# A change to a kernel

A Trainium2 kernel in Tile. Each change is traced through the code before it is run; then its result is given, and at the end why.

## The inputs

From the reference program:

~~~python
D_MODEL = 1024
BATCH = 1
SEQ = 512
DEPTH = 2
GRID_W = 64
CTX_LEN = 256
N_BRANCH = 3
N_MOD = 6
ATTN_HEADS = D_MODEL // 256
ATTN_HD = 64
ATTN_VD = 2 * ATTN_HD
ATTN_W = ATTN_HEADS * ATTN_VD
QBLOCK = 128
ROPE_BASE = 10000.0
ROPE_AXIS_DIM = ATTN_HD // 2
ROPE_FREQS = ROPE_AXIS_DIM // 2
LAMBDA_INIT_BASE = 0.8
LAMBDA_INIT_AMP = 0.6
LAMBDA_INIT_RATE = 0.3
POOL_WINDOWS = (2, 4, 8, 16)
POOL_GROUPS = len(POOL_WINDOWS)
POOL_W = D_MODEL // 2
POOL_GC = POOL_W // POOL_GROUPS
HYENA_W = D_MODEL // 2
HYENA_ORDER = 2
HYENA_SHORT = 3
HYENA_BANDS = 16
HYENA_EMB = 2 * HYENA_BANDS + 1
HYENA_FFN = 64
HYENA_FAST_DECAY = 0.3
HYENA_SLOW_DECAY = 1.5
HYENA_TARGET = 1e-2
FFN_HIDDEN = -(-(8 * D_MODEL) // (3 * 256)) * 256
Q0 = 0
K0 = Q0 + ATTN_W
V0 = K0 + ATTN_W
P0 = V0 + ATTN_W
H0 = P0 + POOL_W
G0 = H0 + (HYENA_ORDER + 1) * HYENA_W
IN_W = G0 + N_BRANCH * D_MODEL
EPS = 1e-6
kernel_name = 'hybrid_diffattn_pool_hyena_dit'
~~~

The reference program's inputs, by name, type and shape:

~~~text
x: float32 [1, 512, 1024]
c: float32 [1, 1024]
ctx: float32 [1, 256, 1024]
c_ctx: float32 [1024]
w_mod: float32 [2, 1024, 6144]
b_mod: float32 [2, 6144]
norm1_g: float32 [2, 1024]
norm2_g: float32 [2, 1024]
w_in: float32 [2, 1024, 6656]
lam_qk: float32 [2, 4, 64]
subln_g: float32 [2, 128]
w_attn_o: float32 [2, 512, 1024]
w_pool: float32 [2, 4, 128, 128]
pool_scale: float32 [2, 512]
w_pool_o: float32 [2, 512, 1024]
w_short: float32 [2, 3, 1536]
b_short: float32 [2, 1536]
hf_w1: float32 [2, 33, 64]
hf_b1: float32 [2, 64]
hf_freq1: float32 [2, 64]
hf_w2: float32 [2, 64, 64]
hf_b2: float32 [2, 64]
hf_freq2: float32 [2, 64]
hf_w3: float32 [2, 64, 2048]
hy_bias: float32 [2, 2, 512]
w_hy_o: float32 [2, 512, 1024]
w_out: float32 [2, 1024, 1024]
w_ffn_in: float32 [2, 1024, 5632]
w_ffn_out: float32 [2, 2816, 1024]
final_g: float32 [1024]
~~~

## The kernel

This version passes the check below. Parts that the changes do not touch are left out, as marked.

~~~python
import math
from contextlib import ExitStack
import numpy as np
import concourse.bass as bass
import concourse.tile as tile
from concourse import mybir
from concourse._compat import with_exitstack
F32 = mybir.dt.float32
F32R = mybir.dt.float32r
AF = mybir.ActivationFunctionType
ALU = mybir.AluOpType
AX = mybir.AxisListType
P = 128
D = 1024
L = 512
C = 256
T = L + C
KD = 8
FH = 22
HEADS = 4
EPS = 1e-6
WIN = (2, 4, 8, 16)
PADC = 8
MAGIC = 12582912.0
INV2PI = 0.15915494309189535
PI_LO = 3.1415925
C1 = 6.28125
C2 = 0.0019340515136718750
C3 = 1.2556660135463881e-06
R_N1, R_N2, R_BM, R_SUB, R_PS, R_WS, R_BS, R_HF = 0, 8, 16, 64, 65, 69, 105, 117
NCOL = 121
FFN_PARTS = (8, 7, 7)
GF = ((1, 1, 1, 4), (2, 2, 2, 4))
def constants():
    f = np.float32
    c = {}
    c["ident"] = np.eye(P, dtype=f)
    w = 2.0 * np.pi * (np.arange(P) + 0.5) / 256.0
    s = np.arange(P)
    ang = s[:, None] * w[None, :]
    c["dft"] = np.stack([np.cos(ang), -np.sin(ang)], 1).astype(f)
    ang = w[:, None] * (s[None, :] + 128)
    c["idft"] = np.stack([np.cos(ang) / 128.0, -np.sin(ang) / 128.0], 1).astype(f)
    sg = np.where(s % 2 == 0, 1.0, -1.0)
# ... lines 45 to 57 left out
    mx = math.log(1e-2) / 0.3
# ... lines 59 to 92 left out
def layouts(inp):
# ... lines 94 to 97 left out
    cols = np.empty((2, P, NCOL), np.float32)
# ... lines 99 to 106 left out
    d["cols"] = cols
    def tiles(w, n):
        k, m = w.shape[1] // P, w.shape[2] // n
        return np.ascontiguousarray(w.reshape(-1, k, P, m, n).transpose(0, 3, 2, 1, 4)).reshape(-1, m, P, k * n)
    d["w_mod_first"] = tiles(inp["w_mod"][0:1, :, 0:2 * D], P)
    d["w_in"] = tiles(inp["w_in"], P)
    d["w_out"] = tiles(inp["w_out"], P)
    d["w_ffn_in"] = tiles(inp["w_ffn_in"], P)
    d["w_ffn_out"] = tiles(inp["w_ffn_out"], P)
    for n in ("w_attn_o", "w_pool_o", "w_hy_o"):
        d[n] = tiles(inp[n], 2 * P)
    for n in ("w_mod", "lam_qk", "w_pool", "hf_w1", "hf_w2", "hf_w3", "hy_bias", "final_g"):
        d[n] = np.ascontiguousarray(inp[n])
    return d
@with_exitstack
def build(ctx: ExitStack, tc: tile.TileContext, io: dict, out: bass.AP, dbg=None):
    nc = tc.nc
    V, A, PE, SP = nc.vector, nc.scalar, nc.tensor, nc.sync
    cst = ctx.enter_context(tc.tile_pool(name="cst", bufs=1))
    sm = ctx.enter_context(tc.tile_pool(name="sm", bufs=4))
    wp = ctx.enter_context(tc.tile_pool(name="wp", bufs=2))
    keep = ctx.enter_context(tc.tile_pool(name="keep", bufs=1))
    dr = ctx.enter_context(tc.tile_pool(name="dr", bufs=1, space=bass.MemoryType.DRAM))
    uid = [0]
    def nm(s):
        uid[0] += 1
        return f"{s}{uid[0]}"
    ph = {}
    def phase(name, **tags):
        st = ExitStack()
        ph["pool"] = st.enter_context(tc.tile_pool(name=name, bufs=1, reuse_waits="tile"))
        ph["tags"] = tags
        return st
    def PT(tag, n, shape, dt=F32):
        size, cnt = ph["tags"][tag]
        assert int(np.prod(shape[1:])) * 4 <= size, (tag, n, shape)
        return ph["pool"].tile(shape, dt, tag=tag, name=nm(n), bufs=cnt)
    def TA(n, dt=F32R, shape=None):
        return keep.tile(shape or [P, T], dt, tag="a", name=nm(n), bufs=16)
    def TH(n, dt=F32):
        return keep.tile([P, T], dt, tag="h", name=nm(n), bufs=8)
    def TP(n, dt=F32, shape=None):
        return PT("p", n, shape or [P, min(ph["tags"]["p"][0] // 4, T)], dt)
    def TB(n, dt=F32, shape=None):
        return PT("b", n, shape or [P, 512], dt)
    def SM(n, w, bufs=4):
        return sm.tile([P, w], F32, tag=f"sm{w}x{bufs}", name=nm(n), bufs=bufs)
    def CT(n, shape, dt=F32):
        return cst.tile(shape, dt, tag=n, name=n)
    ps = {}
    def open_psum(layer):
        st = ExitStack()
        ps["pool"] = st.enter_context(tc.tile_pool(name=f"ps{layer}", bufs=4, space=bass.MemoryType.PSUM))
        ps["layer"] = layer
        return st
    def PX(n="x"):
        return ps["pool"].tile([P, 512], F32, tag="x", name=nm(n), bufs=4)
    LAT, CTX = (0, L), (L, C)
    HALF = ((0, 256), (256, 256))
    class Acc:
        def __init__(self, rng):
            self.rng = rng
            if ps["layer"] == 0:
                t = ps["pool"].tile([P, 1024], F32, tag="d", name=nm("d"), bufs=2)
# ... lines 171 to 173 left out
            else:
                t = ps["pool"].tile([P, 512], F32, tag="d", name=nm("d"), bufs=4)
                self.aps = [t[:, c:c + n] if c < L else PX("dx")[:, 0:n] for c, n in rng]
                self.whole = [(a, c, n) for a, (c, n) in zip(self.aps, rng)]
        def segs(self):
            return [(a, c, n) for a, (c, n) in zip(self.aps, self.rng)]
        def pieces(self):
            return self.whole
    def split_to(hi, lo, src):
        A.copy(hi, src)
        V.tensor_tensor(out=lo, in0=src, in1=hi.bitcast(F32), op=ALU.subtract)
    def units(src, K, mts, xs, rng, evict):
        per = 2 if K <= 4 else 1
        def step(m):
            n = K * per * P
            raw = wp.tile([P, 1024], F32, tag="wr", name=nm("wr"), bufs=3)
            SP.dma_start(out=raw[:, 0:n], in_=src(m))
            wh = wp.tile([P, 1024], F32R, tag="wh", name=nm("wh"), bufs=2)
            wl = wp.tile([P, 1024], F32R, tag="wl", name=nm("wl"), bufs=2)
            with tc.high_priority(offset=3000):
                split_to(wh[:, 0:n], wl[:, 0:n], raw[:, 0:n])
            x = xs() if callable(xs) else xs
            for j in range(per):
                acc = Acc(rng)
                for k in range(K):
                    for pi, (w, xi) in enumerate(((wh, 0), (wh, 1), (wl, 0))):
                        c0 = (k * per + j) * P
                        for o, c, nn in acc.segs():
                            PE.matmul(o, w[:, c0:c0 + P], x[k][xi][:, c:c + nn],
                                      start=(k == 0 and pi == 0), stop=(k == K - 1 and pi == 2))
                evict(m + j, acc)
        return [lambda m=m: step(m) for m in mts]
    def rstd(src, n, inv_n, name):
        t = SM(name + "t", n)
        V.tensor_scalar(out=t[:], in0=src, scalar1=inv_n, scalar2=EPS, op0=ALU.mult, op1=ALU.add)
# ... lines 209 to 213 left out
        V.tensor_tensor(out=q[:], in0=r[:], in1=r[:], op=ALU.mult)
        V.tensor_tensor(out=q[:], in0=q[:], in1=t[:], op=ALU.mult)
        V.tensor_scalar(out=q[:], in0=q[:], scalar1=-0.5, scalar2=1.5, op0=ALU.mult, op1=ALU.add)
        r2 = SM(name + "z", n)
        V.tensor_tensor(out=r2[:], in0=r[:], in1=q[:], op=ALU.mult)
# ... lines 219 to 227 left out
    def sumsq_add(st, hk, c0, n):
        cs = slice(c0, c0 + n)
        if c0 not in st:
            st[c0] = keep.tile([P, L], F32, tag="ssq", name=nm("ssq"), bufs=2)
            A.activation(st[c0][:, 0:n], hk[:, cs], AF.Square)
        else:
            sq = TB("sq")
            A.activation(sq[:, 0:n], hk[:, cs], AF.Square)
            V.tensor_tensor(out=st[c0][:, 0:n], in0=st[c0][:, 0:n], in1=sq[:, 0:n], op=ALU.add)
    def stats(src, n):
        o = PX("st")
        for j in range(n):
            PE.matmul(o[:, j:j + 1], src[:, j * P:(j + 1) * P], ones[:, 0:1], start=True, stop=True)
        return o[:, 0:n]
    def norm_range(hs, st, rng, g, sh, a):
        c0, n = rng
        s = 0 if c0 < L else 1
        r = rstd(stats(st[c0], n // P), n // P, 1.0 / D, "n")
        b = spread(r, 0, n // P)
        cs = slice(c0, c0 + n)
        for k in range(KD):
            if len(a) <= k:
                a.append((TA("ah"), TA("al")))
            hi, lo = a[k]
            t = TB("nt")
            V.scalar_tensor_tensor(out=t[:, 0:n], in0=hs[k][:, cs], scalar=g[s][:, k:k + 1], in1=b,
                                   op0=ALU.mult, op1=ALU.mult)
            A.activation(hi[:, cs], t[:, 0:n], AF.Identity, bias=sh[s][:, k:k + 1])
            V.scalar_tensor_tensor(out=lo[:, cs], in0=t[:, 0:n], scalar=sh[s][:, k:k + 1],
                                   in1=hi[:, cs].bitcast(F32), op0=ALU.add, op1=ALU.subtract)
    cols = [CT(f"cols{l}", [P, NCOL]) for l in range(2)]
    mods = [CT(f"mod{l}", [P, 48, 2]) for l in range(2)]
    cact = CT("cact", [P, 8, 2])
    def mod_first(n, tag):
        o = PX("mo")
        ov = o[:, 0:16].rearrange("p (m v) -> p m v", v=2)
        for m in range(8):
            src = io["w_mod_first"][0, n * 8 + m]
            if tag == "a":
                hv = [TA("wm", F32, [P, 512]) for _ in range(2)]
                for h in range(2):
                    SP.dma_start(out=hv[h][:], in_=src[:, h * 512:(h + 1) * 512])
                raw = [hv[k // 4][:, (k % 4) * P:(k % 4 + 1) * P] for k in range(8)]
            else:
                t = PT(tag, "wm", [P, 1024])
                SP.dma_start(out=t[:], in_=src)
                raw = [t[:, k * P:(k + 1) * P] for k in range(8)]
            for k in range(8):
                PE.matmul(ov[:, m, :], raw[k], cact[:, k, :], start=(k == 0), stop=(k == 7))
        for v in range(2):
            V.tensor_tensor(out=mods[0][:, n * 8:n * 8 + 8, v], in0=ov[:, :, v],
                            in1=cols[0][:, R_BM + n * 8:R_BM + n * 8 + 8], op=ALU.add)
    def mod_steps(l, n, nv):
        for hf in range(2):
            acc = [TB("ma") for _ in range(nv)]
            for k in range(8):
                raw = TB("mr")
                SP.dma_start(out=raw[:], in_=io["w_mod"][l][k * P:(k + 1) * P,
                                                           n * 1024 + hf * 512:n * 1024 + (hf + 1) * 512])
                for v in range(nv):
                    sc = cact[:, k, v:v + 1]
                    if k == 0:
                        V.tensor_scalar(out=acc[v][:], in0=raw[:], scalar1=sc, scalar2=None, op0=ALU.mult)
                    else:
                        V.scalar_tensor_tensor(out=acc[v][:], in0=raw[:], scalar=sc, in1=acc[v][:],
                                               op0=ALU.mult, op1=ALU.add)
                if k < 7:
                    yield False
            o = PX("mo")
            for v in range(nv):
                for m in range(4):
                    PE.matmul(o[:, v * 4 + m:v * 4 + m + 1], acc[v][:, m * P:(m + 1) * P], ones[:, 0:1],
                              start=True, stop=True)
            m0 = n * 8 + hf * 4
            for v in range(nv):
                V.tensor_tensor(out=mods[l][:, m0:m0 + 4, v], in0=o[:, v * 4:v * 4 + 4],
                                in1=cols[l][:, R_BM + m0:R_BM + m0 + 4], op=ALU.add)
            yield True
    background = []
    whole = [True]
    def pump(n=1):
        while n and background:
            try:
                whole[0] = next(background[0])
                n -= 1
            except StopIteration:
                background.pop(0)
    def settle():
        while not whole[0]:
            pump()
    def finish():
        while background:
            pump()
    def norm_cols(l, which, nv):
        sc = 1 if which == 0 else 4
        r = R_N1 if which == 0 else R_N2
        g, sh = [], []
        for v in range(nv):
            t = CT(f"g{l}{which}{v}", [P, 8])
            V.scalar_tensor_tensor(out=t[:], in0=mods[l][:, sc * 8:sc * 8 + 8, v], scalar=1.0,
                                   in1=cols[l][:, r:r + 8], op0=ALU.add, op1=ALU.mult)
            s = CT(f"s{l}{which}{v}", [P, 8])
            V.tensor_copy(s[:], mods[l][:, (sc - 1) * 8:sc * 8, v])
            g.append(t)
            sh.append(s)
        return g, sh
    HY0 = dict(fm=(3072, 4), mh=(3072, 2), b=(2048, 10), y=(4096, 4), w=(4096, 1), u=(6144, 2),
               kl=(14336, 1), kc=(6144, 1))
    HY1 = dict(fm=(2048, 4), mh=(2048, 2), b=(2048, 9), y=(4096, 4), w=(4096, 1), u=(6144, 2), kl=(14336, 2))
    psum = open_psum(0)
    pst = phase("hyena0", **HY0)
    SP.dma_start(out=cact[:], in_=io["cc"])
    SP.dma_start(out=cols[0][:], in_=io["cols"][0])
    ident = CT("ident", [P, P])
    SP.dma_start(out=ident[:], in_=io["ident"])
    ones = CT("ones", [P, P])
    V.memset(ones[:], 1.0)
    hs = [TH("h") for _ in range(KD)]
    for k in range(KD):
        SP.dma_start(out=hs[k][:], in_=io["ht"][k])
    A.activation(cact[:], cact[:], AF.Silu)
    mod_first(1, "a")
    dft = TB("dftraw")
    SP.dma_start(out=dft[:, 0:256], in_=io["dft"].rearrange("p r f -> p (r f)"))
    idft = CT("idft", [P, 2, P])
    SP.dma_start(out=idft[:], in_=io["idft"])
    sgn = CT("sgn", [P, 2])
    SP.dma_start(out=sgn[:], in_=io["sgn"])
    st = {}
    for k in range(KD):
        for c0, n in (LAT, CTX):
            sumsq_add(st, hs[k], c0, n)
    dfth, dftl, idfth, idftl = (CT(n, [P, 2, P], F32R) for n in ("dfth", "dftl", "idfth", "idftl"))
    split_to(dfth[:].rearrange("p r f -> p (r f)"), dftl[:].rearrange("p r f -> p (r f)"), dft[:, 0:256])
    split_to(idfth[:], idftl[:], idft[:])
    def sin_of(dst, src, b, f, n):
        w = src.shape[1]
        x, t = TB("sx")[:, 0:w], TB("sn")[:, 0:w]
        V.tensor_scalar(out=x, in0=src, scalar1=b, scalar2=f, op0=ALU.add, op1=ALU.mult)
        V.tensor_scalar(out=t, in0=x, scalar1=INV2PI, scalar2=MAGIC, op0=ALU.mult, op1=ALU.add)
        V.tensor_scalar(out=t, in0=t, scalar1=-MAGIC, scalar2=None, op0=ALU.add)
        for cc in (C1, C2, C3):
            V.scalar_tensor_tensor(out=x, in0=t, scalar=-cc, in1=x, op0=ALU.mult, op1=ALU.add)
        V.tensor_scalar(out=x, in0=x, scalar1=PI_LO, scalar2=-PI_LO, op0=ALU.min, op1=ALU.max)
        A.activation(dst, x, AF.Sin)
    def filter_mlp(l):
        W = T if l == 0 else L
        rng = [LAT, CTX] if l == 0 else [LAT]
        z = [PT("fm", "z", [P, W]) for _ in range(2)]
        for d in range(2):
            SP.dma_start(out=z[d][0:33, 0:W], in_=io["zt"][:, d, 0:W])
        w12 = TB("w12", shape=[P, 2, 64])
        SP.dma_start(out=w12[0:33, 0, :], in_=io["hf_w1"][l])
        SP.dma_start(out=w12[0:64, 1, :], in_=io["hf_w2"][l])
        SP.dma_start(out=w12[64:128, 1, :], in_=io["hf_w2"][l])
        cl = cols[l]
        acc = Acc(rng)
        for d in range(2):
            for o, c0, nn in acc.segs():
                PE.matmul(o[64 * d:64 * d + 64, :], w12[0:33, 0, :], z[d][0:33, c0:c0 + nn], start=True, stop=True)
        h1 = PT("fm", "fh1", [P, W])
        for i, (o, c0, nn) in enumerate(acc.segs()):
            sin_of(h1[:, c0:c0 + nn], o, cl[:, R_HF:R_HF + 1], cl[:, R_HF + 1:R_HF + 2], i)
        acc = Acc(rng)
        for d in range(2):
            rs = slice(64 * d, 64 * d + 64)
            for o, c0, nn in acc.segs():
                PE.matmul(o[rs, :], w12[rs, 1, :], h1[rs, c0:c0 + nn], start=True, stop=True)
        h2 = PT("fm", "fh2", [P, W])
        for i, (o, c0, nn) in enumerate(acc.segs()):
            sin_of(h2[:, c0:c0 + nn], o, cl[:, R_HF + 2:R_HF + 3], cl[:, R_HF + 3:R_HF + 4], i)
        hh, hl = PT("mh", "fhh", [P, W], F32R), PT("mh", "fhl", [P, W], F32R)
        split_to(hh[:, 0:W], hl[:, 0:W], h2[:, 0:W])
        raw = PT("y", "w3", [P, 2, 512])
        for d in range(2):
            SP.dma_start(out=raw[64 * d:64 * d + 64].rearrange("p o c -> p (o c)"),
                         in_=io["hf_w3"][l][:, d * 1024:(d + 1) * 1024])
        w3 = PT("w", "w3", [P, 2, 512])
        V.tensor_copy(w3[:], raw[:])
        return hh, hl, w3
    def w3_cols(mlp, cg):
        w = TB("w3s", F32R, [P, 2, 2, P])
        src = mlp[2][:, :, cg * P:(cg + 1) * P]
        A.copy(w[:, 0], src)
        V.tensor_tensor(out=w[:, 1], in0=src, in1=w[:, 0].bitcast(F32), op=ALU.subtract)
        return w
    def filters(l, mlp, cg, lat):
        hh, hl, _ = mlp
# ... lines 416 to 421 left out
        K = PT("kl" if lat else "kc", "K", [P, 2, nd, 2, P])
        acc = TB("fa", shape=[P, 2, 2, P])
        af = acc[:].rearrange("p b o c -> p (b o c)")
        pairs = [-4, -2, 2, 0] if lat else [-2, 0]
        G = {}
# ... lines 427 to 435 left out
        SP.dma_start(out=brow[:, 0, :].rearrange("q (o c) -> q o c", o=2), in_=io["hy_bias"][l:l + 1, :, cc])
# ... lines 437 to 519 left out
    class Conv:
        def __init__(self, l, mlp, cg, lat):
            self.l, self.mlp, self.cg, self.lat = l, mlp, cg, lat
            self.nb = 4 if lat else 2
            self.w = self.nb * P
            self.base = 0 if lat else L
            self.ready = False
        def filt(self):
            if not self.ready:
                self.K, self.rinv = filters(self.l, self.mlp, self.cg, self.lat)
                self.ready = True
        def start(self, v, x1, x2):
            nb, w = self.nb, self.w
            self.x2 = x2
            dg = TB("dgr", shape=[P, P])
            V.tensor_scalar(out=dg[:], in0=ident[:], scalar1=self.rinv[:, 0:1], scalar2=None, op0=ALU.mult)
            o, o2 = PX("vt"), PX("x1t")
            for b in range(nb):
                ts = slice(self.base + b * P, self.base + (b + 1) * P)
                PE.transpose(o[:, b * P:(b + 1) * P], v[:, ts], ident[:])
                PE.matmul(o2[:, b * P:(b + 1) * P], x1[:, ts], dg[:], start=True, stop=True)
            vh, vl = TB("vh", F32R), TB("vl", F32R)
            split_to(vh[:, 0:w], vl[:, 0:w], o[:, 0:w])
            self.xt = TB("x1s")
            A.copy(self.xt[:, 0:w], o2[:, 0:w])
            self.U = forward(vh, vl, nb)
        def first(self):
            self.y = spectral(self.K, 0, self.U, self.nb)
        def middle(self):
            nb, w, y = self.nb, self.w, self.y
            yh, yl = PT("y", "yh", [P, nb, 2, P], F32R), PT("y", "yl", [P, nb, 2, P], F32R)
            split_to(yh[:], yl[:], y[:])
            o = PX("zo")
            n = 0
            for r in range(2):
                for a, bb in ((idfth, yh), (idfth, yl), (idftl, yh)):
                    PE.matmul(o[:, 0:w], a[:, r, :], bb[:, :, r, :], start=(n == 0), stop=(n == 5))
                    n += 1
            z = TB("z")
            V.tensor_tensor(out=z[:, 0:w], in0=o[:, 0:w], in1=self.xt[:, 0:w], op=ALU.mult)
            zh, zl = TB("zh", F32R), TB("zl", F32R)
            split_to(zh[:, 0:w], zl[:, 0:w], z[:, 0:w])
            self.U = forward(zh, zl, nb)
        def second(self):
            nb, w = self.nb, self.w
            ds = slice(self.base, self.base + w)
            y = spectral(self.K, 1, self.U, nb)
            o = PX("yo")
            for i in range(nb):
                for r in range(2):
                    PE.matmul(o[:, i * P:(i + 1) * P], y[:, i, r, :], idft[:, r, :], start=(r == 0), stop=(r == 1))
            V.scalar_tensor_tensor(out=self.x2[:, ds], in0=o[:, 0:w], scalar=self.rinv[:, 1:2],
                                   in1=self.x2[:, ds], op0=ALU.mult, op1=ALU.mult)
    swap = list(range(16, 32)) + list(range(0, 16))
    def layer(l, hs, st, pst, mlp):
        last = l == 1
        cx = not last
        W = T if cx else L
        cl = cols[l]
        rng = [LAT, CTX] if cx else [LAT]
        cuts = [LAT, CTX] if cx else list(HALF)
        streams = [False, True] if cx else [True]
        win = lambda m: io["w_in"][l, m]
        convs = [Conv(l, mlp, cg, lat) for cg in range(4) for lat in streams]
        convs[0].filt()
        g1, s1 = norm_cols(l, 0, 2)
        a = []
        for r in (LAT, CTX):
            norm_range(hs, st, r, g1, s1, a)
        if l:
            hsp = dr.tile([KD, P, T], F32, name=f"hsp{l}")
            for k in range(KD):
                SP.dma_start(out=hsp[k, :, 0:W], in_=hs[k][:, 0:W])
        else:
            hsp = io["ht"]
            convs[1].filt()
        ysp = dr.tile([4, P, T], F32, name=f"ysp{l}")
        gsp = dr.tile([24, P, T], F32, name=f"gsp{l}")
        def gate(mt, acc):
            g = TP("gt") if "p" in ph["tags"] else TH("gt")
            for o, c0, nn in acc.pieces():
                A.activation(g[:, c0:c0 + nn], o, AF.Sigmoid)
            SP.dma_start(out=gsp[mt - 28, :, 0:W], in_=g[:, 0:W])
        gates = units(win, 8, range(28, 52), a, rng, gate)
        def fill(n):
            for _ in range(n):
                if gates:
                    gates.pop(0)()
        fm = {}
        def short(mt, acc):
            j = mt - 16
            y = TH("x2") if j >= 8 else PT("fm", "fm", [P, W])
            for o, c0, nn in acc.pieces():
                A.activation(y[:, c0:c0 + nn], o, AF.Identity, scale=cl[:, R_WS + 12 + j:R_WS + 13 + j],
                             bias=cl[:, R_BS + j:R_BS + j + 1])
            for tap, (a0, b0) in ((0, (1, 0)), (24, (0, 1))):
                for o, c0, nn in acc.segs():
                    V.scalar_tensor_tensor(out=y[:, c0 + a0:c0 + nn - b0], in0=o[:, b0:nn - a0],
                                           scalar=cl[:, R_WS + tap + j:R_WS + tap + j + 1],
                                           in1=y[:, c0 + a0:c0 + nn - b0], op0=ALU.mult, op1=ALU.add)
            fm[j] = y
        def hin(cg):
            for u in units(win, 8, [16 + cg, 20 + cg, 24 + cg], a, rng, short):
                u()
        hin(0)
        convs[0].start(fm[0], fm[4], fm[8])
        for i, u in enumerate(convs):
            nxt = convs[i + 1] if i + 1 < len(convs) else None
            u.first()
            fill(GF[l][0])
            u.middle()
            if nxt:
                nxt.filt()
                if nxt.cg != u.cg:
                    hin(nxt.cg)
                nxt.start(fm[nxt.cg], fm[4 + nxt.cg], fm[8 + nxt.cg])
            fill(GF[l][1])
            u.second()
            if nxt is None or nxt.cg != u.cg:
                SP.dma_start(out=ysp[u.cg, :, 0:W], in_=u.x2[:, 0:W])
            fill(GF[l][2])
        fill(len(gates) - GF[l][3])
        pst.close()
        pst = phase(f"att{l}", p=(3168, 20), b=(2048, 15))
        rope = [TB("rope") for _ in range(2)]
        for i in range(2):
            SP.dma_start(out=rope[i][:], in_=io["rope"][:, i, :])
        qkv = [{} for _ in range(HEADS)]
        def roped(mt, acc):
            hi, lo = TP("qh", F32R), TP("ql", F32R)
            segs = acc.segs()
            o = segs[0][0]
            sw, t1 = TB("sw"), TB("rt")
            V.stream_shuffle(out=sw[:], in_=o, mask=swap)
            V.tensor_tensor(out=sw[:], in0=sw[:], in1=rope[1][:], op=ALU.mult)
            V.tensor_tensor(out=t1[:], in0=o, in1=rope[0][:], op=ALU.mult)
            V.tensor_tensor(out=t1[:], in0=t1[:], in1=sw[:], op=ALU.add)
            split_to(hi[:, 0:L], lo[:, 0:L], t1[:])
            if len(segs) > 1:
                split_to(hi[:, L:T], lo[:, L:T], segs[1][0])
            qkv[mt % 4]["q" if mt < 4 else "k"] = (hi, lo)
        def vtok(mt, acc):
            vf = TP("vf")
            for o, c0, nn in acc.pieces():
                A.copy(vf[:, c0:c0 + nn], o)
            hi, lo = TP("vth", F32R), TP("vtl", F32R)
            for j0, n in ((0, 4), (4, 2)):
                o = PX("vtp")
                for j in range(n):
                    PE.transpose(o[:, j * P:(j + 1) * P], vf[:, (j0 + j) * P:(j0 + j + 1) * P], ident[:])
                split_to(hi[:, j0 * P:(j0 + n) * P], lo[:, j0 * P:(j0 + n) * P], o[:, 0:n * P])
            qkv[mt % 4]["v"] = (hi, lo)
        def qkv_units(h):
            return (units(win, 8, [h], a, rng, roped) + units(win, 8, [4 + h], a, [LAT, CTX], roped)
                    + units(win, 8, [8 + h], a, [LAT, CTX], vtok))
        def weights(h, q0, lat):
            (qh, ql), (kh, kl) = qkv[h]["q"], qkv[h]["k"]
            qs = slice(q0, q0 + P)
            sl = [PX("s"), PX("s")] if lat else None
            if ps["layer"] == 0:
                sct = ps["pool"].tile([P, 2, 512], F32, tag="d", name=nm("sc"), bufs=2)
                scs = [sct[:, m, 0:256] for m in range(2)]
            else:
                scs = [ps["pool"].tile([P, 512], F32, tag="d", name=nm("sc"), bufs=4)[:, 0:256] for _ in range(2)]
            for m in range(2):
                rs = slice(64 * m, 64 * m + 64)
                for pi, (x, y) in enumerate(((qh, kh), (qh, kl), (ql, kh))):
                    kw = dict(start=(pi == 0), stop=(pi == 2))
                    if lat:
                        PE.matmul(sl[m][:], x[rs, qs], y[rs, 0:L], **kw)
                    PE.matmul(scs[m], x[rs, qs], y[rs, L:T], **kw)
            mx = SM("mx", 8, bufs=6)
            for m in range(2):
                V.tensor_reduce(out=mx[:, m:m + 1], in_=scs[m], axis=AX.X, op=ALU.max)
            if lat:
                for m in range(2):
                    V.tensor_reduce(out=mx[:, 2 + m:3 + m], in_=sl[m][:], axis=AX.X, op=ALU.max)
                V.tensor_tensor(out=mx[:, 0:2], in0=mx[:, 0:2], in1=mx[:, 2:4], op=ALU.max)
            V.tensor_scalar(out=mx[:, 4:6], in0=mx[:, 0:2], scalar1=-0.125, scalar2=None, op0=ALU.mult)
            su = SM("su", 8, bufs=6)
            ec = TB("ec")
            el = []
            for m in range(2):
                A.activation(ec[:, m * 256:m * 256 + 256], scs[m], AF.Exp, scale=0.125, bias=mx[:, 4 + m:5 + m],
                             accum_out=su[:, m:m + 1])
                if lat:
                    e = TB("el")
                    A.activation(e[:], sl[m][:], AF.Exp, scale=0.125, bias=mx[:, 4 + m:5 + m],
                                 accum_out=su[:, 2 + m:3 + m])
                    el.append(e)
            if lat:
                V.tensor_tensor(out=su[:, 0:2], in0=su[:, 0:2], in1=su[:, 2:4], op=ALU.add)
            V.reciprocal(su[:, 4:6], su[:, 0:2])
            V.tensor_tensor(out=su[:, 6:7], in0=su[:, 5:6], in1=nlam[:, l:l + 1], op=ALU.mult)
            aw = TP("aw")
            for e0, e1, c0, nn in (([(el[0][:], el[1][:], 0, L)] if lat else [])
                                   + [(ec[:, 0:256], ec[:, 256:512], L, C)]):
                A.activation(aw[:, c0:c0 + nn], e0, AF.Copy, scale=su[:, 4:5])
                V.scalar_tensor_tensor(out=aw[:, c0:c0 + nn], in0=e1, scalar=su[:, 6:7],
                                       in1=aw[:, c0:c0 + nn], op0=ALU.mult, op1=ALU.add)
            return aw
        def values(h, aws, lat, ot):
            nq = len(aws)
            q0 = 0 if lat else L
            vh, vl = qkv[h]["v"]
            kts = list(range(6)) if lat else [4, 5]
            ats = []
            for kt in kts:
                o = PX("at")
                for i in range(nq):
                    PE.transpose(o[:, i * P:(i + 1) * P], aws[i][:, kt * P:(kt + 1) * P], ident[:])
                ah, al = TB("ath", F32R), TB("atl", F32R)
                split_to(ah[:, 0:nq * P], al[:, 0:nq * P], o[:, 0:nq * P])
                ats.append((ah, al))
            o = PX("av")
            n = 0
            for kt, (ah, al) in zip(kts, ats):
                ks = slice(kt * P, (kt + 1) * P)
                for x, y in ((vh, ah), (vh, al), (vl, ah)):
                    PE.matmul(o[:, 0:nq * P], x[:, ks], y[:, 0:nq * P], start=(n == 0),
                              stop=(n == 3 * len(kts) - 1))
                    n += 1
            A.copy(ot[:, q0:q0 + nq * P], o[:, 0:nq * P])
        def subnorm(ot):
            sq = TP("osq")
            A.activation(sq[:, 0:W], ot[:, 0:W], AF.Square)
            nt = W // P
            r = rstd(stats(sq, nt), nt, 1.0 / P, "o")
            for c0, n in rng:
                b = spread(r, c0 // P, n // P)
                cs = slice(c0, c0 + n)
                V.scalar_tensor_tensor(out=ot[:, cs], in0=ot[:, cs], scalar=subg[:, l:l + 1], in1=b,
                                       op0=ALU.mult, op1=ALU.mult)
        LP = PADC + L + PADC
        PB = LP + C + PADC
        mixed = []
        def pool(mt, acc):
            g = mt - 12
            u = TP("pu", shape=[P, PB])
# ... lines 759 to 795 left out
            mixed.append(mx)
        if cx:
            for n in (2, 3, 4):
                background.append(mod_steps(0, n, 2))
        oraw = []
        for u in qkv_units(0):
            u()
        for h in range(HEADS):
            dense = units(win, 8, [12 + h], a, rng, pool)
            dense += qkv_units(h + 1) if h + 1 < HEADS else gates
            def fill(n):
                for _ in range(n):
                    if dense:
                        dense.pop(0)()
                        pump(2)
            ot = TH("ot")
            aws = []
            for i in range(4):
                aws.append(weights(h, i * P, True))
                if i != 2:
                    fill(1)
            values(h, aws, True, ot)
            if cx:
                aws = [weights(h, L + i * P, False) for i in range(2)]
                values(h, aws, False, ot)
            fill(9)
            subnorm(ot)
            oraw.append(ot)
        settle()
        pst.close()
        pw = T if cx else L
        pst = phase(f"mrg{l}", p=(4 * pw, 26 if cx else 38), b=(2048, 6))
        def split_all(ts):
            res = []
            for t in ts:
                hi, lo = TP("sh", F32R), TP("sl", F32R)
                split_to(hi[:, 0:W], lo[:, 0:W], t[:, 0:W])
                res.append((hi, lo))
            return res
        mg = {}
# ... lines 836 to 841 left out
        def ev_p(d, acc):
            mg[d] = gated(8 + d, acc)
        def ev_a(d, acc):
            g = gated(d, acc)
            V.tensor_tensor(out=mg[d][:, 0:W], in0=mg[d][:, 0:W], in1=g[:, 0:W], op=ALU.add)
# ... lines 847 to 868 left out
        pst = phase(f"ffn{l}", p=(4 * pw, 23 if cx else 32), b=(2048, 12))
        h2 = {}
        st2 = {}
        def ev_out(d, acc):
            for o, c0, nn in acc.segs():
                if d not in h2:
                    h2[d] = TH("h")
                    SP.dma_start(out=h2[d][:, 0:W], in_=hsp[d, :, 0:W])
                cs = slice(c0, c0 + nn)
                s = 0 if c0 < L else 1
                V.scalar_tensor_tensor(out=h2[d][:, cs], in0=o, scalar=mods[l][:, 16 + d, s:s + 1],
                                       in1=h2[d][:, cs], op0=ALU.mult, op1=ALU.add)
                sumsq_add(st2, h2[d], c0, nn)
        g2, s2 = norm_cols(l, 1, 1 if last else 2)
        a = []
        for r in cuts:
            for u in units(lambda m: io["w_out"][l, m], 8, range(8), [ms[d] for d in range(8)], [r], ev_out):
                u()
            norm_range([h2[d] for d in range(8)], st2, r, g2, s2, a)
        hs = [h2[d] for d in range(8)]
        if cx:
            background.append(mod_steps(0, 5, 2))
            for n in range(6):
                background.append(mod_steps(1, n, 2 if n < 2 else 1))
        f0 = 0
        st3 = {}
        sg, hid = {}, {}
        def ev_gate(f, acc):
            if f not in sg:
                sg[f] = TP("si")
            for o, c0, nn in acc.pieces():
                A.activation(sg[f][:, c0:c0 + nn], o, AF.Silu)
        def ev_up(mt, acc):
            f = mt - FH
            if f not in hid:
                hid[f] = (TP("hh", F32R), TP("hl", F32R))
            hi, lo = hid[f]
            for o, c0, nn in acc.pieces():
                cs = slice(c0, c0 + nn)
                V.tensor_tensor(out=sg[f][:, cs], in0=o, in1=sg[f][:, cs], op=ALU.mult)
                split_to(hi[:, cs], lo[:, cs], sg[f][:, cs])
        def ffn_in(f, r):
            wsrc = lambda m: io["w_ffn_in"][l, m]
            for u in units(wsrc, 8, [f], a, r, ev_gate) + units(wsrc, 8, [FH + f], a, r, ev_up):
                u()
                pump(2)
        for pi, n in enumerate(FFN_PARTS):
            final = pi == len(FFN_PARTS) - 1
            fs = list(range(f0, f0 + n))
            if pi == 0:
                for r in cuts:
                    for f in fs[:2]:
                        ffn_in(f, [r])
                fs = fs[2:]
            for f in fs:
                ffn_in(f, rng)
            def ev_h(d, acc):
                for o, c0, nn in acc.segs():
                    cs = slice(c0, c0 + nn)
                    s = 0 if c0 < L else 1
                    V.scalar_tensor_tensor(out=hs[d][:, cs], in0=o, scalar=mods[l][:, 40 + d, s:s + 1],
                                           in1=hs[d][:, cs], op0=ALU.mult, op1=ALU.add)
                    if final:
                        sumsq_add(st3, hs[d], c0, nn)
            for r in ([[c] for c in cuts] if final else [rng]):
                for u in units(lambda m: io["w_ffn_out"][l, m][:, f0 * P:(f0 + n) * P], n, range(8),
                               [hid[f] for f in range(f0, f0 + n)], r, ev_h):
                    u()
                    pump(2)
                if final and last:
                    finish_out(hs, st3, r[0])
            f0 += n
        finish()
        pst.close()
        return hs, st3
    gb = []
    def finish_out(hs, st, r):
        c0, n = r
        if not gb:
            for i in range(2):
                gb.append(TB("gb"))
                SP.dma_start(out=gb[i][:], in_=io["final_g"][i * 512:(i + 1) * 512].partition_broadcast(P))
        rr = rstd(stats(st[c0], n // P), n // P, 1.0 / D, "f")
        for j in range(n // P):
            for hf in range(2):
                o = PX("fo")
                for k in range(4):
                    PE.transpose(o[:, k * P:(k + 1) * P], hs[hf * 4 + k][:, c0 + j * P:c0 + (j + 1) * P], ident[:])
                t = TB("fo")
                V.scalar_tensor_tensor(out=t[:], in0=o[:], scalar=rr[:, j:j + 1],
                                       in1=gb[hf][:], op0=ALU.mult, op1=ALU.mult)
                SP.dma_start(out=out[0, c0 + j * P:c0 + (j + 1) * P, hf * 512:(hf + 1) * 512], in_=t[:])
    mlp = filter_mlp(0)
    mod_first(0, "y")
    edge = CT("edge", [P, 4, 2, 8])
    SP.dma_start(out=edge[:], in_=io["edge"].rearrange("p (g s i) -> p g s i", g=4, s=2))
    SP.dma_start(out=cols[1][:], in_=io["cols"][1])
    lrow = TB("lrow", shape=[1, 2, 4, 64])
    SP.dma_start(out=lrow[:], in_=io["lam_qk"].rearrange("(o l) q d -> o l q d", o=1))
    lam_p = TB("lamp", shape=[1, 4, 64])
    lr = lrow[:].rearrange("o l (a b) d -> o (l a) b d", b=2)
    V.tensor_tensor(out=lam_p[:], in0=lr[:, :, 0, :], in1=lr[:, :, 1, :], op=ALU.mult)
    lam_s = CT("lams", [1, 8])
    V.tensor_reduce(out=lam_s[:, 0:4], in_=lam_p[:], axis=AX.X, op=ALU.add)
    A.activation(lam_s[:, 4:8], lam_s[:, 0:4], AF.Exp)
    lam_init = [0.8 - 0.6 * math.exp(-0.3 * l) for l in range(2)]
    lam_d = CT("lamd", [1, 2])
    for l in range(2):
        V.tensor_tensor(out=lam_d[:, l:l + 1], in0=lam_s[:, 4 + 2 * l:5 + 2 * l],
                        in1=lam_s[:, 5 + 2 * l:6 + 2 * l], op=ALU.subtract)
        V.tensor_scalar(out=lam_d[:, l:l + 1], in0=lam_d[:, l:l + 1], scalar1=lam_init[l], scalar2=-1.0,
                        op0=ALU.add, op1=ALU.mult)
    o = PX("lm")
    PE.matmul(o[:, 0:2], ones[0:1, :], lam_d[:], start=True, stop=True)
    nlam = CT("nlam", [P, 2])
    V.tensor_copy(nlam[:], o[:, 0:2])
    subg = CT("subg", [P, 2])
    for l in range(2):
        V.tensor_scalar(out=subg[:, l:l + 1], in0=cols[l][:, R_SUB:R_SUB + 1],
                        scalar1=1.0 - lam_init[l], scalar2=None, op0=ALU.mult)
    hs, st = layer(0, hs, st, pst, mlp)
    psum.close()
    psum = open_psum(1)
    pst = phase("hyena1", **HY1)
    mlp = filter_mlp(1)
    layer(1, hs, st, pst, mlp)
    psum.close()
_OUT = (1, L, D)
def kernel(**inputs):
    import concourse.bacc as bacc
    from concourse.bass_utils import run_bass_kernel_spmd
    nc = bacc.Bacc("TRN2", target_bir_lowering=False, num_devices=1)
    arrays, io = {}, {}
    data = layouts({n: np.asarray(a) for n, a in inputs.items()})
    data.update(constants())
    for n, a in data.items():
        arrays[f"in_{n}_dram"] = a
        io[n] = nc.dram_tensor(f"in_{n}_dram", a.shape, mybir.dt.from_np(a.dtype), kind="ExternalInput").ap()
    out = nc.dram_tensor("out_0_dram", _OUT, F32, kind="ExternalOutput").ap()
    with tile.TileContext(nc) as tc:
        build(tc, io, out)
    r = run_bass_kernel_spmd(nc, [arrays], core_ids=[0])
    return r.results[0]["out_0_dram"]
~~~

## The check

Each version is built for the chip and then run in the instruction-level simulator with its race detector on. The run must end, and the outputs must be finite and agree with the reference within bounds. A version can fail by a data race, a semaphore race, a deadlock, NaN or inf, wrong values, a read of memory that it has not written, or a refusal by the build. The simulator fills memory that was never written with NaN and refuses most reads of bytes that still belong to an earlier tile. Tile gives a tile its slot at its first write; tiles of one tag take their slots in the order in which the code first writes them, while other ready work may be reordered; a deadlock over slots is found when the kernel is built.

## Change 1, to the kernel above

~~~diff
--- before.py
+++ after.py
@@ -30,7 +30,7 @@
 R_N1, R_N2, R_BM, R_SUB, R_PS, R_WS, R_BS, R_HF = 0, 8, 16, 64, 65, 69, 105, 117
 NCOL = 121
 FFN_PARTS = (8, 7, 7)
-GF = ((1, 1, 1, 4), (2, 2, 2, 4))
+GF = (((1, 1, 0), (0, 1, 1)) * 3 + ((1, 1, 1), (1, 2, 2)), ((2, 1, 2), (2, 1, 2), (2, 1, 2), (2, 2, 2)))
 def constants():
     f = np.float32
     c = {}
@@ -121,7 +121,7 @@
 @with_exitstack
 def build(ctx: ExitStack, tc: tile.TileContext, io: dict, out: bass.AP, dbg=None):
     nc = tc.nc
-    V, A, PE, SP = nc.vector, nc.scalar, nc.tensor, nc.sync
+    V, A, PE, SP, G = nc.vector, nc.scalar, nc.tensor, nc.sync, nc.gpsimd
     cst = ctx.enter_context(tc.tile_pool(name="cst", bufs=1))
     sm = ctx.enter_context(tc.tile_pool(name="sm", bufs=4))
     wp = ctx.enter_context(tc.tile_pool(name="wp", bufs=2))
@@ -258,25 +258,46 @@
     cols = [CT(f"cols{l}", [P, NCOL]) for l in range(2)]
     mods = [CT(f"mod{l}", [P, 48, 2]) for l in range(2)]
     cact = CT("cact", [P, 8, 2])
-    def mod_first(n, tag):
+    def mods_first():
         o = PX("mo")
         ov = o[:, 0:16].rearrange("p (m v) -> p m v", v=2)
-        for m in range(8):
-            src = io["w_mod_first"][0, n * 8 + m]
-            if tag == "a":
-                hv = [TA("wm", F32, [P, 512]) for _ in range(2)]
+        acc = [[TB("ma") for _ in range(2)] for _ in range(2)]
+        tiles, rows = [], []
+        for i in range(8):
+            hv = [TA("wm", F32, [P, 512]) for _ in range(2)]
+            for h in range(2):
+                SP.dma_start(out=hv[h][:], in_=io["w_mod_first"][0, 8 + i, :, h * 512:(h + 1) * 512])
+            tiles.append(hv)
+            if i < 4:
+                t = PT("y", "wm", [P, 1024])
+            elif i < 7:
+                t = wp.tile([P, 1024], F32, tag="wr", name=nm("wr"), bufs=3)
+            else:
+                t = PT("w", "wm", [P, 1024])
+            SP.dma_start(out=t[:], in_=io["w_mod"][0][i * P:(i + 1) * P, 0:1024])
+            rows.append(t)
+        for i in range(8):
+            for k in range(8):
+                PE.matmul(ov[:, i, :], tiles[i][k // 4][:, (k % 4) * P:(k % 4 + 1) * P], cact[:, k, :],
+                          start=(k == 0), stop=(k == 7))
+            for v in range(2):
                 for h in range(2):
-                    SP.dma_start(out=hv[h][:], in_=src[:, h * 512:(h + 1) * 512])
-                raw = [hv[k // 4][:, (k % 4) * P:(k % 4 + 1) * P] for k in range(8)]
-            else:
-                t = PT(tag, "wm", [P, 1024])
-                SP.dma_start(out=t[:], in_=src)
-                raw = [t[:, k * P:(k + 1) * P] for k in range(8)]
-            for k in range(8):
-                PE.matmul(ov[:, m, :], raw[k], cact[:, k, :], start=(k == 0), stop=(k == 7))
+                    src = rows[i][:, h * 512:(h + 1) * 512]
+                    if i == 0:
+                        V.tensor_scalar(out=acc[v][h][:], in0=src, scalar1=cact[:, i, v:v + 1], scalar2=None,
+                                        op0=ALU.mult)
+                    else:
+                        V.scalar_tensor_tensor(out=acc[v][h][:], in0=src, scalar=cact[:, i, v:v + 1],
+                                               in1=acc[v][h][:], op0=ALU.mult, op1=ALU.add)
         for v in range(2):
-            V.tensor_tensor(out=mods[0][:, n * 8:n * 8 + 8, v], in0=ov[:, :, v],
-                            in1=cols[0][:, R_BM + n * 8:R_BM + n * 8 + 8], op=ALU.add)
+            for m in range(8):
+                PE.matmul(o[:, 16 + v * 8 + m:17 + v * 8 + m], acc[v][m // 4][:, (m % 4) * P:(m % 4 + 1) * P],
+                          ones[:, 0:1], start=True, stop=True)
+        for v in range(2):
+            V.tensor_tensor(out=mods[0][:, 8:16, v], in0=ov[:, :, v], in1=cols[0][:, R_BM + 8:R_BM + 16],
+                            op=ALU.add)
+            V.tensor_tensor(out=mods[0][:, 0:8, v], in0=o[:, 16 + v * 8:24 + v * 8],
+                            in1=cols[0][:, R_BM:R_BM + 8], op=ALU.add)
     def mod_steps(l, n, nv):
         for hf in range(2):
             acc = [TB("ma") for _ in range(nv)]
@@ -323,10 +344,10 @@
         r = R_N1 if which == 0 else R_N2
         g, sh = [], []
         for v in range(nv):
-            t = CT(f"g{l}{which}{v}", [P, 8])
+            t = CT(nm(f"g{l}{which}{v}"), [P, 8])
             V.scalar_tensor_tensor(out=t[:], in0=mods[l][:, sc * 8:sc * 8 + 8, v], scalar=1.0,
                                    in1=cols[l][:, r:r + 8], op0=ALU.add, op1=ALU.mult)
-            s = CT(f"s{l}{which}{v}", [P, 8])
+            s = CT(nm(f"s{l}{which}{v}"), [P, 8])
             V.tensor_copy(s[:], mods[l][:, (sc - 1) * 8:sc * 8, v])
             g.append(t)
             sh.append(s)
@@ -346,7 +367,6 @@
     for k in range(KD):
         SP.dma_start(out=hs[k][:], in_=io["ht"][k])
     A.activation(cact[:], cact[:], AF.Silu)
-    mod_first(1, "a")
     dft = TB("dftraw")
     SP.dma_start(out=dft[:, 0:256], in_=io["dft"].rearrange("p r f -> p (r f)"))
     idft = CT("idft", [P, 2, P])
@@ -571,7 +591,7 @@
             V.scalar_tensor_tensor(out=self.x2[:, ds], in0=o[:, 0:w], scalar=self.rinv[:, 1:2],
                                    in1=self.x2[:, ds], op0=ALU.mult, op1=ALU.mult)
     swap = list(range(16, 32)) + list(range(0, 16))
-    def layer(l, hs, st, pst, mlp):
+    def layer(l, a, hs, pst, mlp, conv):
         last = l == 1
         cx = not last
         W = T if cx else L
@@ -581,18 +601,13 @@
         streams = [False, True] if cx else [True]
         win = lambda m: io["w_in"][l, m]
         convs = [Conv(l, mlp, cg, lat) for cg in range(4) for lat in streams]
-        convs[0].filt()
-        g1, s1 = norm_cols(l, 0, 2)
-        a = []
-        for r in (LAT, CTX):
-            norm_range(hs, st, r, g1, s1, a)
+        convs[0] = conv
         if l:
             hsp = dr.tile([KD, P, T], F32, name=f"hsp{l}")
             for k in range(KD):
                 SP.dma_start(out=hsp[k, :, 0:W], in_=hs[k][:, 0:W])
         else:
             hsp = io["ht"]
-            convs[1].filt()
         ysp = dr.tile([4, P, T], F32, name=f"ysp{l}")
         gsp = dr.tile([24, P, T], F32, name=f"gsp{l}")
         def gate(mt, acc):
@@ -626,27 +641,29 @@
         for i, u in enumerate(convs):
             nxt = convs[i + 1] if i + 1 < len(convs) else None
             u.first()
-            fill(GF[l][0])
+            fill(GF[l][i][0])
             u.middle()
             if nxt:
                 nxt.filt()
                 if nxt.cg != u.cg:
                     hin(nxt.cg)
                 nxt.start(fm[nxt.cg], fm[4 + nxt.cg], fm[8 + nxt.cg])
-            fill(GF[l][1])
+            fill(GF[l][i][1])
             u.second()
             if nxt is None or nxt.cg != u.cg:
                 SP.dma_start(out=ysp[u.cg, :, 0:W], in_=u.x2[:, 0:W])
-            fill(GF[l][2])
-        fill(len(gates) - GF[l][3])
+            fill(GF[l][i][2])
         pst.close()
         pst = phase(f"att{l}", p=(3168, 20), b=(2048, 15))
         rope = [TB("rope") for _ in range(2)]
         for i in range(2):
             SP.dma_start(out=rope[i][:], in_=io["rope"][:, i, :])
         qkv = [{} for _ in range(HEADS)]
+        qz = [[TP("qz", F32R) for _ in range(2)] for _ in range(2)]
+        for m in range(2):
+            for t in qz[m]:
+                G.memset(t[64 - 64 * m:128 - 64 * m, :].bitcast(F32), 0.0)
         def roped(mt, acc):
-            hi, lo = TP("qh", F32R), TP("ql", F32R)
             segs = acc.segs()
             o = segs[0][0]
             sw, t1 = TB("sw"), TB("rt")
@@ -654,10 +671,17 @@
             V.tensor_tensor(out=sw[:], in0=sw[:], in1=rope[1][:], op=ALU.mult)
             V.tensor_tensor(out=t1[:], in0=o, in1=rope[0][:], op=ALU.mult)
             V.tensor_tensor(out=t1[:], in0=t1[:], in1=sw[:], op=ALU.add)
-            split_to(hi[:, 0:L], lo[:, 0:L], t1[:])
-            if len(segs) > 1:
-                split_to(hi[:, L:T], lo[:, L:T], segs[1][0])
-            qkv[mt % 4]["q" if mt < 4 else "k"] = (hi, lo)
+            src = [(t1, 0, L)] + ([(segs[1][0], L, C)] if len(segs) > 1 else [])
+            if mt < 4:
+                for t, c0, n in src:
+                    for m in range(2):
+                        rs = slice(64 * m, 64 * m + 64)
+                        split_to(qz[m][0][rs, c0:c0 + n], qz[m][1][rs, c0:c0 + n], t[rs, 0:n])
+            else:
+                hi, lo = TP("kh", F32R), TP("kl", F32R)
+                for t, c0, n in src:
+                    split_to(hi[:, c0:c0 + n], lo[:, c0:c0 + n], t[:, 0:n])
+                qkv[mt % 4]["k"] = (hi, lo)
         def vtok(mt, acc):
             vf = TP("vf")
             for o, c0, nn in acc.pieces():
@@ -670,27 +694,23 @@
                 split_to(hi[:, j0 * P:(j0 + n) * P], lo[:, j0 * P:(j0 + n) * P], o[:, 0:n * P])
             qkv[mt % 4]["v"] = (hi, lo)
         def qkv_units(h):
-            return (units(win, 8, [h], a, rng, roped) + units(win, 8, [4 + h], a, [LAT, CTX], roped)
-                    + units(win, 8, [8 + h], a, [LAT, CTX], vtok))
+            return (units(win, 8, [8 + h], a, [LAT, CTX], vtok) + units(win, 8, [4 + h], a, [LAT, CTX], roped)
+                    + units(win, 8, [h], a, rng, roped))
         def weights(h, q0, lat):
-            (qh, ql), (kh, kl) = qkv[h]["q"], qkv[h]["k"]
+            kh, kl = qkv[h]["k"]
             qs = slice(q0, q0 + P)
             sl = [PX("s"), PX("s")] if lat else None
-            if ps["layer"] == 0:
-                sct = ps["pool"].tile([P, 2, 512], F32, tag="d", name=nm("sc"), bufs=2)
-                scs = [sct[:, m, 0:256] for m in range(2)]
-            else:
-                scs = [ps["pool"].tile([P, 512], F32, tag="d", name=nm("sc"), bufs=4)[:, 0:256] for _ in range(2)]
+            sct = PX("sc")
+            scs = [sct[:, m * 256:m * 256 + 256] for m in range(2)]
             for m in range(2):
-                rs = slice(64 * m, 64 * m + 64)
+                qh, ql = qz[m]
                 for pi, (x, y) in enumerate(((qh, kh), (qh, kl), (ql, kh))):
                     kw = dict(start=(pi == 0), stop=(pi == 2))
                     if lat:
-                        PE.matmul(sl[m][:], x[rs, qs], y[rs, 0:L], **kw)
-                    PE.matmul(scs[m], x[rs, qs], y[rs, L:T], **kw)
+                        PE.matmul(sl[m][:], x[:, qs], y[:, 0:L], **kw)
+                    PE.matmul(scs[m], x[:, qs], y[:, L:T], **kw)
             mx = SM("mx", 8, bufs=6)
-            for m in range(2):
-                V.tensor_reduce(out=mx[:, m:m + 1], in_=scs[m], axis=AX.X, op=ALU.max)
+            V.tensor_reduce(out=mx[:, 0:2], in_=sct[:].rearrange("p (m k) -> p m k", m=2), axis=AX.X, op=ALU.max)
             if lat:
                 for m in range(2):
                     V.tensor_reduce(out=mx[:, 2 + m:3 + m], in_=sl[m][:], axis=AX.X, op=ALU.max)
@@ -807,18 +827,18 @@
                 for _ in range(n):
                     if dense:
                         dense.pop(0)()
-                        pump(2)
+                        pump(3)
             ot = TH("ot")
             aws = []
             for i in range(4):
                 aws.append(weights(h, i * P, True))
-                if i != 2:
+                if i < 3:
                     fill(1)
+            awc = [weights(h, L + i * P, False) for i in range(2)] if cx else None
+            fill(9)
             values(h, aws, True, ot)
             if cx:
-                aws = [weights(h, L + i * P, False) for i in range(2)]
-                values(h, aws, False, ot)
-            fill(9)
+                values(h, awc, False, ot)
             subnorm(ot)
             oraw.append(ot)
         settle()
@@ -881,6 +901,7 @@
                 sumsq_add(st2, h2[d], c0, nn)
         g2, s2 = norm_cols(l, 1, 1 if last else 2)
         a = []
+        nxt = []
         for r in cuts:
             for u in units(lambda m: io["w_out"][l, m], 8, range(8), [ms[d] for d in range(8)], [r], ev_out):
                 u()
@@ -907,18 +928,18 @@
                 cs = slice(c0, c0 + nn)
                 V.tensor_tensor(out=sg[f][:, cs], in0=o, in1=sg[f][:, cs], op=ALU.mult)
                 split_to(hi[:, cs], lo[:, cs], sg[f][:, cs])
-        def ffn_in(f, r):
+        def ffn_in(f, r, n=2):
             wsrc = lambda m: io["w_ffn_in"][l, m]
             for u in units(wsrc, 8, [f], a, r, ev_gate) + units(wsrc, 8, [FH + f], a, r, ev_up):
                 u()
-                pump(2)
+                pump(n)
         for pi, n in enumerate(FFN_PARTS):
             final = pi == len(FFN_PARTS) - 1
             fs = list(range(f0, f0 + n))
             if pi == 0:
                 for r in cuts:
                     for f in fs[:2]:
-                        ffn_in(f, [r])
+                        ffn_in(f, [r], 0)
                 fs = fs[2:]
             for f in fs:
                 ffn_in(f, rng)
@@ -930,6 +951,8 @@
                                            in1=hs[d][:, cs], op0=ALU.mult, op1=ALU.add)
                     if final:
                         sumsq_add(st3, hs[d], c0, nn)
+            if final:
+                finish()
             for r in ([[c] for c in cuts] if final else [rng]):
                 for u in units(lambda m: io["w_ffn_out"][l, m][:, f0 * P:(f0 + n) * P], n, range(8),
                                [hid[f] for f in range(f0, f0 + n)], r, ev_h):
@@ -937,10 +960,11 @@
                     pump(2)
                 if final and last:
                     finish_out(hs, st3, r[0])
+                elif final and r[0] == LAT:
+                    norm_range(hs, st3, LAT, *norm_cols(1, 0, 2), nxt)
             f0 += n
-        finish()
         pst.close()
-        return hs, st3
+        return hs, st3, nxt
     gb = []
     def finish_out(hs, st, r):
         c0, n = r
@@ -959,7 +983,9 @@
                                        in1=gb[hf][:], op0=ALU.mult, op1=ALU.mult)
                 SP.dma_start(out=out[0, c0 + j * P:c0 + (j + 1) * P, hf * 512:(hf + 1) * 512], in_=t[:])
     mlp = filter_mlp(0)
-    mod_first(0, "y")
+    conv = Conv(0, mlp, 0, False)
+    conv.filt()
+    mods_first()
     edge = CT("edge", [P, 4, 2, 8])
     SP.dma_start(out=edge[:], in_=io["edge"].rearrange("p (g s i) -> p g s i", g=4, s=2))
     SP.dma_start(out=cols[1][:], in_=io["cols"][1])
@@ -986,12 +1012,20 @@
     for l in range(2):
         V.tensor_scalar(out=subg[:, l:l + 1], in0=cols[l][:, R_SUB:R_SUB + 1],
                         scalar1=1.0 - lam_init[l], scalar2=None, op0=ALU.mult)
-    hs, st = layer(0, hs, st, pst, mlp)
+    g1, s1 = norm_cols(0, 0, 2)
+    a0 = []
+    for r in (LAT, CTX):
+        norm_range(hs, st, r, g1, s1, a0)
+    hs, st, a1 = layer(0, a0, hs, pst, mlp, conv)
     psum.close()
     psum = open_psum(1)
     pst = phase("hyena1", **HY1)
     mlp = filter_mlp(1)
-    layer(1, hs, st, pst, mlp)
+    conv = Conv(1, mlp, 0, True)
+    conv.filt()
+    g1, s1 = norm_cols(1, 0, 2)
+    norm_range(hs, st, CTX, g1, s1, a1)
+    layer(1, a1, hs, pst, mlp, conv)
     psum.close()
 _OUT = (1, L, D)
 def kernel(**inputs):
~~~

### Trace

1. Hunks in order.
- `GF`: per-conv gate counts; `fill(len(gates) - GF[l][3])` goes.
- `G = nc.gpsimd`.
- `mods_first` replaces `mod_first`: one PX bank, 4 TB, 16 TA, four tiles of tag `y`, three `wr`, one of tag `w`.
- `norm_cols`: unique constant names.
- The early `mod_first(1, "a")` is removed.
- `layer` takes `a` and `conv`; the first filter and norms move outside it.
- Attention: four long-lived `qz` tiles of tag `p`, memset on GpSimd; full 128-row score products; `sct` moves from tag `d` to PX.
- `qkv_units` order reversed; `pump(3)`; values after `fill(9)`.
- FFN: `ffn_in(..., 0)`, `finish()` earlier, LAT norm of layer 1 inside layer 0.
- Top level: `conv.filt()`, `mods_first()`, norms.

2. Gate counts. Layer 0: 3*(2+2) + 3 + 5 = 20 of 24, leaving 4. Layer 1: 5+5+5+6 = 21, leaving 3. With `dense += gates` at h=3, layer 0 has pool plus 4: three go in the loop and two in `fill(9)`. Layer 1 has pool plus 3, also consumed. No gate is lost.

3. Is `mods_first` correct in arithmetic? The TA half uses `w_mod_first` rows 8+i, giving columns 8:16 of `mods[0]`. The row half uses `w_mod[0]` rows i*128 and columns 0:1024, scaled by `cact[:, i, v]`, accumulated, then reduced by ones; `acc[v][m // 4]` selects the right half. The results go to 0:8, with the biases at `R_BM`. `cact` is activated long before. In the bank, each group of eight ends before the next `start`, and the later 16 columns are single-shot groups. The values are right provided the tiles can be written.

4. Can those tiles get slots? The setting is still `HY0 = dict(fm=(3072, 4), mh=(3072, 2), b=(2048, 10), y=(4096, 4), w=(4096, 1), ...)`; no hunk touches it. Trips of the first loop:
- i=0 to 3: `PT("y", "wm", [P, 1024])`, 4096 B, four slots. Tag `y` was used by `raw` in `filter_mlp`, released after `V.tensor_copy(w3[:], raw[:])`.
- i=4 to 6: `wr`, three slots, first use.
- i=7: `PT("w", "wm", [P, 1024])`, 4096 B, one slot. Is it free?
- TA: sixteen wm tiles in 16 slots, no `a0` yet.

5. Tag `w`. `mlp = filter_mlp(0)` now precedes `mods_first()`, and inside it stands `w3 = PT("w", "w3", [P, 2, 512])`, 2*512*4 = 4096 B, the tag's only slot. It is returned in `mlp`. Who reads it last? `src = mlp[2][:, :, cg * P:(cg + 1) * P]` in `w3_cols`, one 128-column slice per cg. The filters of cg 1, 2 and 3 need it, called through `nxt.filt()` in `layer`. The call of `w3_cols` lies in left-out lines of `filters`, but `w3_cols` has no printed caller, `filters` is handed `mlp` and `cg`, and its printed line `hh, hl, _ = mlp` leaves the third member to such a helper. So `w3` is released only after the cg=3 filter. The DMA into `wm` for i=7 must wait for that.

6. Can the cg=3 filter run before the i=7 DMA? The reader `w3_cols` writes `TB("w3s")` of tag `b`. Tiles of one tag are first written in code order. Between `mods_first` and the later filters, `norm_range` writes `TB("nt")` with `scalar=g[s][:, k:k + 1]`. That g is built by `norm_cols(0, 0, 2)` from `mods[0][:, 8:16, v]`, and `sh` from `mods[0][:, 0:8, v]`. The nt write itself needs g, which needs `V.tensor_tensor(out=mods[0][:, 8:16, v], in0=ov[:, :, v], ...)`. That one reads the TA half only, so perhaps nt can pass without rows[7].

7. That loophole has to be followed. `ov` group i uses `tiles[i]`, not `rows[i]`, so columns 8:16 need no `w` tile unless the matmuls or V ops are held by tag order. The ah write `A.activation(hi[:, cs], t[:, 0:n], AF.Identity, bias=sh[s][:, k:k + 1])` reads `sh`, a copy of `mods[0][:, 0:8, v]`. This is written from `o[:, 16 + v * 8:24 + v * 8]`, the product of `acc[v]`, whose last addition is `rows[7]`. So no ah exists before the i=7 DMA. An nt tile stays live until its ah and lo are written, and the two ranges ask for 16 of them from ten `b` slots, with the four `ma` tiles also unreleased. The nt sequence therefore stalls after at most six tiles, and no later `w3s` can be first written.

8. An independent closure: conv 0's K in `kc=(6144, 1)` is held until `spectral` has used it, which needs `fm` from `hin(0)`, which needs `a`. The next context filter writes the same tag. So either way:
w tile of i=7 -> release of `w3` -> cg 1 to 3 filters -> `nt` slots (and `kc`) -> `ah` -> `sh` -> `mods[0][:, 0:8]` -> `acc` -> `rows[7]` -> w tile of i=7.
This is a cycle through slots, present on every schedule. The earlier code put its second set in tag `y`, whose holder `raw` dies at once, so the cycle is new.

9. Remaining places, attention. `qz` is rewritten by the q unit of h+1. `dense` is pool, v, k, q; the three `fill(1)` take pool, v and k, and q falls in `fill(9)` after all six `weights`. No score read meets the next head's q. The opposite 64 rows stay zero by the memset on partitions 64:128 or 0:64. The k halves multiplied by zero were written whole. `sct` holds m=0 and m=1 as consecutive groups in one bank; the second `start` clears bits only, and m=0 is complete by then. By the Trainium skill's PSUM page this loses no data.

10. Tag `p` in attention: qz 4, k and v of two heads 8, aw 6 make 18 of 20, with `vf`, `pu` and gate tiles passing through. `pool` is partly left out, so this count is not settled here; it lies later than the cycle.

11. Pumps. Layer 0 attention: 17 units * 3 = 51 against 48 yields. FFN: 24 pumps come before the first `ev_h`, against 16 for `mods[0][:, 40:48]`. `finish()` precedes `norm_cols(1, 0, 2)`, so `mods[1]` is complete. The `nxt` TA tiles follow the last read of the FFN's `a`. These close.

12. Weighing. The certain fault, met first, is the one-slot tag `w`: the eighth row tile waits for `w3`, whose later readers wait for results of that row. Deadlock over slots, to be found while the kernel is built. The tag `p` pressure is only possible and later. Forecast: deadlock.

Verdict before the run: it deadlocks (chance of passing: 4 in 100).

### Result

The version deadlocked.

~~~text
DeadlockException: Deadlock detected!
Tile wm99_366 (needed by I-367, InstDMACopy from kernel.py::277) is waiting for a slot of tag 'w' of pool 'hyena0' (bufs=1); all of that tag's slots are held by w344_230.
Tile wh166_764 (needed by I-766, InstTensorCopy from kernel.py::183) is waiting for a slot of tag 'wh' of pool 'wp' (bufs=2); all of that tag's slots are held by wh156_642, wh161_703.
Tile wr305_1338 (needed by I-1339, InstDMACopy from kernel.py::190) is waiting for a slot of tag 'wr' of pool 'wp' (bufs=3); all of that tag's slots are held by wr165_762, wr183_860, wr252_1128.
If the tiles on a line above must be live at the same time, raise bufs= for their tag or give some of them another tag.
  line 1042, in kernel: with tile.TileContext(nc) as tc:
~~~

## Trying a fix

Steps 5 to 8 found this fault. The refused `wm99_366` is the eighth row tile, and `w344_230` is the `w3` of step 5. The `wh` and `wr` lines are likely its followers. Only the i=7 tag needs to change; `kl` (14336, 1) is first written, as printed, by a later filter.

~~~diff
--- before.py
+++ after.py
@@ -274,5 +274,5 @@
                 t = wp.tile([P, 1024], F32, tag="wr", name=nm("wr"), bufs=3)
             else:
-                t = PT("w", "wm", [P, 1024])
+                t = PT("kl", "wm", [P, 1024])
             SP.dma_start(out=t[:], in_=io["w_mod"][0][i * P:(i + 1) * P, 0:1024])
             rows.append(t)
~~~

The 4096-byte row fits the slot of `kl`, which by the printed lines is empty while only the context filter has run. Its readers need `cact` and the `ma` tiles, so it is freed before the first latent K. No space is added. What remains is whatever the deadlock hid: tag `p` in attention, whose left-out pool lines may keep tiles, and the `qz` memset through a float32 view of an operand that a float32r matmul reads. Chance of passing: 70 in 100.

The patched version passed the check.

The run confirms that moving the eighth row tile to `kl` removes the deadlock and that no second fault lay behind it: neither tag `p` nor the `qz` memset failed. The patched version was not run on a chip. The patch cures the fault and keeps every part of the change. It adds a wait: the first latent `K` must wait until that row is read. By step 7 the filter that makes this `K` waits for the row in any case, since its `b` tiles come after the `nt` tiles.

## Why change 1 failed

The deciding rule is that a slot stays held until its tile's last access, so a tile that feeds a reader of the holder cannot wait for the holder's slot. It comes from the code and the message. Before the change only `w3` asked for tag `w` in this phase by the printed lines, and `mod_first(0, "y")` took its rows from a tag of four slots.

The later filters follow `hin(0)` and `start`, which need `a`. Which of their slots closes the cycle, `b` or `kc`, is not shown, since the message names neither tag.

On a chip. The build stops while the instructions are being ordered, so no program exists and nothing reaches a chip.

The trace in hindsight. Steps 5 to 8 decided it: the one-slot tag `w`, its holder `w3`, and the dependence of `ah` on `rows[7]`.

Step 11's count holds: part 0 pumps in six `ffn_in` calls of two units, 12 calls of `pump(2)`, so up to 24 yields come before the first `ev_h`, against the 16 that `mods[0][:, 40:48]` needs.

Step 7 leaves out one hold: `o` is one PSUM bank, the V reads of `ov` stand after the products of `acc` in the code, and Tile serializes two engines' accesses to one bank of a tile, so columns 8:16 wait for `rows[7]` as well. Its conclusion stands, and the message lists no `nt` tile waiting for tag `b`.

Steps 5 and 8 lean on left-out lines of `filters` and `spectral`. Step 10's `p` count stayed open; the patched version keeps that code and passed, so the slots of `p` suffice.

To carry over. When a change puts a temporary into a tag whose slots may all be held, find the tiles that hold them and their last accesses. Check that a slot is freed without the temporary's result, counting dependences through data and through the slots and write order of other tags.
